# A change to a kernel

A Trainium2 kernel in Tile for eight cores. Each change is traced through the code before it is run; then its result is given, and at the end why.

## The inputs

From the reference program:

~~~python
D_MODEL = 1024
BATCH = 1
SEQ = 256
DEPTH = 2
HEAD_DIM = 64
N_HEADS_SB = 8
N_HEADS_RET = 8
N_HEADS_SWA = 16
N_KV_SWA = 4
WINDOW = 128
Q_BLOCK = 128
RET_CHUNK = 128
ROPE_THETA = 10000.0
N_GROUPS = 4
EXPERTS_PER_GROUP = 8
N_EXPERTS = N_GROUPS * EXPERTS_PER_GROUP
TOP_K_IN_GROUP = 2
D_EXPERT = 512
MOE_BLOCK = 256
EPS = 1e-6
W_SB = N_HEADS_SB * HEAD_DIM
W_RET = N_HEADS_RET * HEAD_DIM
IN_AB = 3 * W_SB + 4 * W_RET
OUT_AB = W_SB + W_RET
W_Q_SWA = N_HEADS_SWA * HEAD_DIM
W_KV_SWA = N_KV_SWA * HEAD_DIM
IN_C = W_Q_SWA + 2 * W_KV_SWA
N_EVEN = (DEPTH + 1) // 2
N_ODD = DEPTH // 2
kernel_name = 'hybrid_sb_retnet_swa_hmoe'
_drawn_inputs = setup_float32
def setup_float32(seed: int = 0) -> dict:
    key = jax.random.key(0)
    ks = jax.random.split(key, 20)
    f32 = jnp.float32
    nrm = lambda k, shape, fan_in: jax.random.normal(k, shape, f32) * (fan_in ** -0.5)
    return {
        'x': jax.random.normal(ks[0], (BATCH, SEQ, D_MODEL), f32),
        'attn_norm_g': 1.0 + 0.02 * jax.random.normal(ks[1], (DEPTH, D_MODEL), f32),
        'ffn_norm_g': 1.0 + 0.02 * jax.random.normal(ks[2], (DEPTH, D_MODEL), f32),
        'w_in_ab': nrm(ks[3], (N_EVEN, D_MODEL, IN_AB), D_MODEL),
        'w_out_ab': nrm(ks[4], (N_EVEN, OUT_AB, D_MODEL), OUT_AB),
        'ret_gn_g': 1.0 + 0.02 * jax.random.normal(ks[5], (N_EVEN, W_RET), f32),
        'w_in_c': nrm(ks[6], (N_ODD, D_MODEL, IN_C), D_MODEL),
        'b_in_c': 0.02 * jax.random.normal(ks[7], (N_ODD, IN_C), f32),
        'sinks': 0.5 * jax.random.normal(ks[8], (N_ODD, N_HEADS_SWA), f32),
        'w_out_c': nrm(ks[9], (N_ODD, W_Q_SWA, D_MODEL), W_Q_SWA),
        'b_out_c': 0.02 * jax.random.normal(ks[10], (N_ODD, D_MODEL), f32),
        'w_group': nrm(ks[11], (DEPTH, D_MODEL, N_GROUPS), D_MODEL),
        'w_expert_router': nrm(ks[12], (DEPTH, D_MODEL, N_EXPERTS), D_MODEL),
        'w_gate': nrm(ks[13], (DEPTH, N_EXPERTS, D_MODEL, D_EXPERT), D_MODEL),
        'w_up': nrm(ks[14], (DEPTH, N_EXPERTS, D_MODEL, D_EXPERT), D_MODEL),
        'w_down': nrm(ks[15], (DEPTH, N_EXPERTS, D_EXPERT, D_MODEL), D_EXPERT),
        'final_norm_g': 1.0 + 0.02 * jax.random.normal(ks[16], (D_MODEL,), f32),
    }
def setup_float32(seed=0):
    import zlib
    import numpy as np
    out = dict(_drawn_inputs(seed))
    spreads = {}
    factors = {'sinks': 4.896, 'final_norm_g': 2.864}
    for name, (base, spread) in spreads.items():
        noise = np.random.default_rng([zlib.crc32(name.encode()), seed]).standard_normal(out[name].shape)
        drawn = base * np.exp(spread * noise) if base else spread * noise
        out[name] = __import__('jax').numpy.asarray(drawn.astype(out[name].dtype))
    for name, factor in factors.items():
        out[name] = (out[name] * factor).astype(out[name].dtype)
    return out
def setup_inputs():
    return {k: jnp.asarray(v).astype(jnp.bfloat16) for k, v in setup_float32(0).items()}
~~~

## The kernel

This version passes the check below.

~~~python
import numpy as np
import ml_dtypes
from concourse import mybir
import concourse.bass as bass
AL = ("core_a", "core_b", "hbm")
BF = mybir.dt.bfloat16
F32 = mybir.dt.float32
F16 = mybir.dt.float16
AF = mybir.ActivationFunctionType
OP = mybir.AluOpType
AX = mybir.AxisListType
ALL = [list(range(8))]
NEG = -1.0e30
EPS = 1e-6
NBUF = 28
FLIGHT = 3
EXTRA_ENGINES = (mybir.EngineType.PE, mybir.EngineType.Activation, mybir.EngineType.DVE, mybir.EngineType.Pool,
                 mybir.EngineType.SP)
def input_shard_spec():
    return {
        "w_gate": (None, AL, None, None),
        "w_up": (None, AL, None, None),
        "w_down": (None, AL, None, None),
        "w_out_c": (None, AL, None),
    }
def _tables():
    P = 128
    i = np.arange(P)
    ident = np.eye(P)
    negu = np.where(i[:, None] >= i[None, :], -1.0, 0.0)
    lstrict = np.where(i[:, None] < i[None, :], 1.0, 0.0)
    perm = np.zeros((P, P))
    for o in range(P):
        b, r = divmod(o, 64)
        if r < 32:
            perm[b * 64 + r + 32, o] = -1.0
        else:
            perm[b * 64 + r - 32, o] = 1.0
    iota1 = np.broadcast_to(np.arange(1, 33)[None, :], (P, 32))
    strict = np.where(i[:, None] < i[None, :], 0.0, NEG)
    zero = np.zeros((P, P))
    sbmask = np.concatenate([strict, zero, strict], 1)
    causal = np.where(i[None, :] <= i[:, None], 0.0, NEG)
    prev = np.where(i[None, :] > i[:, None], 0.0, NEG)
    swmask = np.concatenate([causal, prev, causal], 1)
    pos = np.arange(256, dtype=np.float64)
    inv = 10000.0 ** (-np.arange(0, 64, 2, dtype=np.float64) / 64)
    ang = pos[:, None] * inv[None, :]
    cos = np.tile(np.cos(ang).T, (4, 1))
    sin = np.tile(np.sin(ang).T, (4, 1))
    blk = np.zeros((P, P))
    blk[64:, 64:] = 1.0 / 64
    tokid = i // 32 % 2 * 16 + i % 16
    same = (tokid[:, None] == tokid[None, :]) * 1.0
    tsel = (tokid[:, None] == np.arange(32)[None, :]) * 1.0
    e4 = np.zeros((P, P))
    for j in range(4):
        e4[j] = (i // 64 * 2 + i // 16 % 2 == j) * 1.0
    parts = [("ident", ident), ("negu", negu), ("lstrict", lstrict), ("perm", perm),
             ("iota1", iota1), ("sbmask", sbmask), ("swmask", swmask), ("blk", blk), ("same", same), ("tsel", tsel), ("e4", e4)]
    offs, o = {}, 0
    for n, a in parts:
        offs[n] = (o, a.shape[1])
        o += a.shape[1]
    tab = np.concatenate([a for _, a in parts], 1).astype(ml_dtypes.bfloat16)
    tab16 = np.concatenate([ident, cos, sin], 1).astype(np.float16)
    dec = np.zeros((8, P, 384))
    for h in range(8):
        lg = np.log(1.0 - 2.0 ** (-5.0 - h))
        q = np.arange(256)
        d0 = q[None, :] - i[:, None]
        dd = np.where(d0 >= 0, np.exp(lg * np.maximum(d0, 0)), 0.0)
        dec[h] = np.concatenate([dd, dd[:, :128]], 1)
    return tab, offs, dec.reshape(8 * P, 384).astype(np.float16), tab16
def kernel(tc, ins, outs):
    nc = tc.nc
    tab_np, offs, dec_np, t16_np = _tables()
    t16_d = nc.inline_tensor(t16_np, name="ctab16")
    tab_d = nc.inline_tensor(tab_np, name="ctab")
    dec_d = nc.inline_tensor(dec_np, name="cdec")
    sync_dep = mybir.DependencyInfo(mybir.DependencyClass.Sync, mybir.DependencyReason.DATA)
    V, S, G, T = nc.vector, nc.scalar, nc.gpsimd, nc.tensor
    with tc.sbuf_pool(name="cst", bufs=1) as cst, tc.sbuf_pool(name="wk", bufs=1) as wk_, \
         tc.sbuf_pool(name="ring", bufs=NBUF) as ring, tc.psum_pool(name="ps", bufs=8) as psp:
        def bank(shape, dt=F32):
            return psp.tile(shape, dt, name="bank", tag="bank")
        def after(a_, b_):
            tc.add_manual_dep(a_.ins, b_.ins.name, sync_dep, reason="order on the engine")
        class WK:
            def tile(self, shape, dt, name, tag=None, **kw):
                n = int(np.prod(shape[1:])) * (4 if dt == F32 else 2)
                if tag is not None:
                    return wk_.tile(shape, dt, name=name, tag=tag)
                if n <= 256:
                    return wk_.tile(shape, dt, name=name)
                if n <= 1024:
                    return wk_.tile(shape, dt, name=name, tag="t1", bufs=12)
                if n <= 2048:
                    return wk_.tile(shape, dt, name=name, tag="t2", bufs=7)
                return wk_.tile(shape, dt, name=name, tag="t4", bufs=2)
        wk = WK()
        pid = nc.sync.partition_id()
        pida = nc.scalar.partition_id()
        pidg = nc.gpsimd.partition_id()
        tab = cst.tile([128, tab_np.shape[1]], BF, name="tab")
        S.preload_act_table_set("natural_log_exp_and_others")
        nc.scalar.dma_start(out=tab[:, 0:128], in_=tab_d[:, 0:128])
        ra = cst.tile([8, 128], BF, name="ra")
        nc.scalar.dma_start(out=ra[:], in_=ins["attn_norm_g"][0].rearrange("(k p) -> k p", p=128))
        gnb = cst.tile([128, 1], BF, name="gnb")
        nc.scalar.dma_start(out=gnb[64:128, :], in_=ins["ret_gn_g"][0, bass.ds(pida * 64, 64)].rearrange("(p o) -> p o", o=1))
        x_sb = ring.tile([128, 2, 1024], BF, name="x_sb", tag="wp")
        xv = ins["x"][0].rearrange("(n p) d -> p n d", p=128)
        nc.sync.dma_start(out=x_sb[:, 0], in_=xv[:, 0])
        nc.scalar.dma_start(out=x_sb[:, 1], in_=xv[:, 1])
        win = [ring.tile([128, 8, 4 - i, 64], BF, name=f"win{i}", tag="wp") for i in range(2)]
        wv = ins["w_in_ab"][0].rearrange("(k p) (s h e) -> p k s h e", p=128, s=7, h=8)
        for s_, slot in ((0, 0), (3, 1), (1, 2), (4, 3), (2, 4), (5, 5), (6, 6)):
            nc.sync.dma_start(out=win[slot // 4][:, :, slot % 4].unsqueeze(2), in_=wv[:, :, s_, bass.ds(pid, 1), :])
        nc.sync.dma_start(out=tab[:, 128:], in_=tab_d[:, 128:])
        t16 = cst.tile([128, 640], F16, name="t16")
        nc.sync.dma_start(out=t16[:], in_=t16_d[:, :])
        id16, cosv, sinv = t16[:, 0:128], t16[:, 128:384], t16[:, 384:640]
        dec = cst.tile([128, 384], F16, name="dec")
        nc.sync.dma_start(out=dec[:], in_=dec_d[bass.ds(pid * 128, 128), :])
        wo = cst.tile([128, 1024], BF, name="wo")
        nc.sync.dma_start(out=wo[0:64, :], in_=ins["w_out_ab"][0, bass.ds(pid * 64, 64), :])
        nc.sync.dma_start(out=wo[64:128, :], in_=ins["w_out_ab"][0, bass.ds(pid * 64 + 512, 64), :])
        def C(n):
            o, w = offs[n]
            return tab[:, o:o + w]
        ident = C("ident")
        rows = cst.tile([64, 128], BF, name="rows")
        V.memset(rows[:], 0.0)
        G.dma_start(out=rows[16:32, :], in_=ins["ffn_norm_g"][:, :].rearrange("l (k p) -> (l k) p", p=128))
        xo = cst.tile([128, 256], BF, name="xo")
        for hf in range(2):
            for n in range(2):
                for j in range(2):
                    o_, c_ = 64 * hf + 32 * n + 16 * j, 512 * hf + 256 * j
                    G.dma_start(out=xo[o_:o_ + 16, :], in_=ins["x"][0, bass.ds(pidg * 16 + 128 * n, 16), c_:c_ + 256])
        rq = cst.tile([4, 5, 256], BF, name="rq")
        for v, src in enumerate((ins["ffn_norm_g"][0], ins["attn_norm_g"][1], ins["ffn_norm_g"][1], ins["final_norm_g"][:], ins["b_out_c"][0])):
            G.dma_start(out=rq[:, v], in_=src.rearrange("(j c) -> j c", j=4))
        G.dma_start(out=rows[48:49, :], in_=ins["b_in_c"][:, bass.ds(pidg * 128, 128)])
        kvg = pidg // 2
        G.dma_start(out=rows[49:50, 0:64], in_=ins["b_in_c"][:, bass.ds(kvg * 64 + 1024, 64)])
        G.dma_start(out=rows[49:50, 64:128], in_=ins["b_in_c"][:, bass.ds(kvg * 64 + 1024, 64)])
        bv = cst.tile([1, 64], BF, name="bv")
        G.dma_start(out=bv[:], in_=ins["b_in_c"][:, bass.ds(kvg * 64 + 1280, 64)])
        sinkb = cst.tile([128, 2], BF, name="sinkb")
        G.dma_start(out=sinkb[:], in_=ins["sinks"][0, bass.ds(pidg * 2, 2)].partition_broadcast(128))
        wrb = cst.tile([128, 2, 8, 36], BF, name="wrb")
        epsb = cst.tile([128, 1], F32, name="epsb")
        V.memset(epsb[:], EPS)
        onesb = cst.tile([128, 128], BF, name="onesb")
        V.memset(onesb[:], 1.0)
        ones32 = cst.tile([128, 128], F32, name="ones32")
        V.memset(ones32[:], 1.0)
        negones = cst.tile([128, 128], BF, name="negones")
        V.memset(negones[:], -1.0)
        def rsqrt(out, in_, scale, tmp):
            S.activation(tmp, in_, AF.Ln, bias=epsb[0:in_.shape[0]] if in_.shape[0] < 128 else epsb[:], scale=scale)
            S.activation(out, tmp, AF.Exp, scale=-0.5)
        wpieces = {}
        stream = []
        def queued(d, gate=None):
            if len(stream) >= FLIGHT:
                tc.add_manual_dep(d.ins, stream[-FLIGHT].ins.name, sync_dep, reason="limit weight DMAs in flight")
            if gate is not None:
                after(d, gate)
            stream.append(d)
        def load_piece(l, mat, a, b, gate=None, es=(0, 4)):
            if (l, mat, a, b) not in wpieces:
                wpieces[(l, mat, a, b)] = ring.tile([128, 4, 512], BF, name="wp", tag="wp")
            t = wpieces[(l, mat, a, b)]
            es = slice(*es)
            if mat == "d":
                src = ins["w_down"][l].rearrange("e (k p) (h f) -> p k h e f", p=128, h=2)[:, a, b]
            else:
                src = ins["w_gate" if mat == "g" else "w_up"][l].rearrange("e (k p) f -> p k e f", p=128)[:, a]
            queued(nc.sync.dma_start(out=t[:, es], in_=src[:, es]), gate)
        hT = ring.tile([128, 8, 256], F16, name="hT", tag="wp")
        wqc = cst.tile([128, 8, 128], BF, name="wqc")
        wkc = cst.tile([128, 8, 2, 64], BF, name="wkc")
        wvc = cst.tile([128, 8, 64], BF, name="wvc")
        woc = cst.tile([128, 1024], BF, name="woc")
        kv = pid // 2
        wgn = cst.tile([8, 2, 512], BF, name="wgn")
        def load_router():
            nc.sync.dma_start(out=wgn[:], in_=ins["w_group"].rearrange("l (k p) g -> k l (p g)", k=8))
            for l in range(2):
                nc.sync.dma_start(out=wrb[:, l, :, 4:36], in_=ins["w_expert_router"][l].rearrange("(k p) g -> p k g", p=128))
        wcv = ins["w_in_c"][0].rearrange("(k p) c -> p k c", p=128)
        def load_cq():
            queued(nc.sync.dma_start(out=wqc[:], in_=wcv[:, :, bass.ds(pid * 128, 128)]))
        def load_ckv():
            queued(nc.sync.dma_start(out=wkc[:, :, 0, :], in_=wcv[:, :, bass.ds(kv * 64 + 1024, 64)]))
            queued(nc.sync.dma_start(out=wvc[:], in_=wcv[:, :, bass.ds(kv * 64 + 1280, 64)]))
        def load_woc():
            queued(nc.sync.dma_start(out=woc[:], in_=ins["w_out_c"][0]))
        plan = []
        for l in range(2):
            for m_ in "gu":
                plan += [(l, m_, k, 0) for k in range(8)]
            plan += [(l, "d", fc, h_) for h_ in range(2) for fc in range(4)]
        def loads(n, gate=None):
            for _ in range(n):
                if plan:
                    p_ = plan.pop(0)
                    load_piece(*p_, gate=gate, es=(2, 4) if p_ in wpieces else (0, 4))
        loads(4)
        load_router()
        loads(7)
        pva = bank([128, 8], BF)
        T.transpose(pva[:], ra[:], ident[0:8, 0:8])
        gac = cst.tile([128, 8], F32, name="gac")
        V.tensor_copy(gac[:], pva[:])
        ss = wk.tile([128, 2], F32, name="ss")
        junk = wk.tile([128, 1024], BF, name="junk", tag="rcv")
        rs = wk.tile([128, 2], F32, name="rs")
        ms = wk.tile([128, 2], F32, name="ms")
        gat = gac[:].unsqueeze(2)
        for n in range(2):
            pt = bank([128, 8, 128], BF)
            for k in range(8):
                T.transpose(pt[:, k], x_sb[:, n, k * 128:(k + 1) * 128], ident)
            V.tensor_tensor(hT[:, 0:5, n * 128:(n + 1) * 128], pt[:, 0:5], gat[:, 0:5].to_broadcast([128, 5, 128]), op=OP.mult)
            for k in range(5, 8):
                S.activation(hT[:, k, n * 128:(n + 1) * 128], pt[:, k], AF.Copy, scale=gac[:, k:k + 1])
        for n in range(2):
            S.activation(junk[:], x_sb[:, n], AF.Square, accum_out=ss[:, n:n + 1])
        rsqrt(rs[:], ss[:], 1.0 / 1024, ms[:])
        dg = wk.tile([128, 2, 128], F32, name="dg")
        for n in range(2):
            V.tensor_scalar_mul(dg[:, n], ident, rs[:, n:n + 1])
        prb = bank([128, 256])
        T.matmul(prb[:], lhsT=ones32[:], rhs=dg[:].rearrange("p n c -> p (n c)"), start=True, stop=True)
        rb = wk.tile([128, 256], F32, name="rb")
        S.activation(rb[:], prb[:], AF.Copy)
        pqk = bank([128, 2, 256])
        for gi in range(2):
            for k in range(8):
                T.matmul(pqk[:, gi], lhsT=win[0][:, k, 2 * gi:2 * gi + 2], rhs=hT[:, k], start=(k == 0), stop=(k == 7))
        qkb = wk.tile([128, 2, 256], F16, name="qkb")
        V.scalar_tensor_tensor(qkb[:, 0], pqk[:, 0], 0.125, rb[:], op0=OP.mult, op1=OP.mult)
        V.tensor_tensor(qkb[:, 1], pqk[:, 1], rb[:], op=OP.mult)
        qs = qkb[0:64, 0]
        pvv = bank([128, 2, 2, 64])
        for n in range(2):
            for k in range(8):
                T.matmul(pvv[:, n], lhsT=hT[:, k, n * 128:(n + 1) * 128], rhs=win[1][:, k, 0:2], start=(k == 0), stop=(k == 7))
        pg = bank([128, 256])
        for k in range(8):
            last_mm = T.matmul(pg[64:128, :], lhsT=win[1][:, k, 2, :], rhs=hT[:, k], start=(k == 0), stop=(k == 7))
        gnf = cst.tile([128, 1], F32, name="gnf")
        G.tensor_copy(gnf[64:128, :], gnb[64:128, :])
        pz = bank([128, 384])
        T.matmul(pz[:], lhsT=ident, rhs=C("sbmask"), start=True, stop=False)
        T.matmul(pz[:, 0:256], lhsT=qkb[0:64, 1, 0:128], rhs=qs, start=False, stop=False)
        T.matmul(pz[:, 256:384], lhsT=qkb[0:64, 1, 128:256], rhs=qs[:, 128:256], start=False, stop=True)
        zc = wk.tile([128, 384], F32, name="zc")
        V.tensor_scalar_min(zc[:], pz[:], 40.0)
        ze = wk.tile([128, 384], F32, name="ze")
        S.activation(ze[:], zc[:], AF.Exp)
        zl = wk.tile([128, 384], F32, name="zl")
        S.activation(zl[:], ze[:], AF.Ln, bias=1.0)
        sp = wk.tile([128, 384], F16, name="sp")
        V.tensor_tensor(sp[:], zl[:], pz[:], op=OP.max)
        T.matmul(pz[:, 0:256], lhsT=C("negu"), rhs=sp[:, 0:256], start=False, stop=False, skip_group_check=True)
        T.matmul(pz[:, 128:256], lhsT=negones[:], rhs=sp[:, 256:384], start=False, stop=False, skip_group_check=True)
        T.matmul(pz[:, 256:384], lhsT=C("negu"), rhs=sp[:, 256:384], start=False, stop=True, skip_group_check=True)
        wz = wk.tile([128, 384], F16, name="wz")
        S.activation(wz[:], pz[:], AF.Exp)
        va = wk.tile([128, 2, 64], F16, name="va")
        vr = wk.tile([128, 2, 64], F16, name="vr")
        vmean = wk.tile([128, 2], F32, name="vmean")
        V.tensor_reduce(vmean[:], pvv[:, :, 1, :], axis=AX.X, op=OP.add)
        vms = wk.tile([128, 2], F32, name="vms")
        V.tensor_scalar_mul(vms[:], vmean[:], 1.0 / 64)
        for n in range(2):
            S.activation(va[:, n], pvv[:, n, 0, :], AF.Copy, scale=rs[:, n:n + 1])
            V.tensor_scalar(vr[:, n], pvv[:, n, 1, :], vms[:, n:n + 1], rs[:, n:n + 1], op0=OP.subtract, op1=OP.mult)
        prot = bank([128, 2, 256])
        T.matmul(prot[64:128], lhsT=C("perm")[64:128, 64:128], rhs=qkb[64:128], start=True, stop=True)
        t1 = wk.tile([128, 2, 256], F16, name="t1")
        V.tensor_tensor(t1[64:128], qkb[64:128], cosv[64:128].unsqueeze(1).to_broadcast([64, 2, 256]), op=OP.mult)
        t2 = wk.tile([128, 2, 256], F16, name="t2")
        V.tensor_tensor(t2[64:128], prot[64:128], sinv[64:128].unsqueeze(1).to_broadcast([64, 2, 256]), op=OP.mult)
        qkr = wk.tile([128, 2, 256], F16, name="qkr")
        V.tensor_tensor(qkr[64:128], t1[64:128], t2[64:128], op=OP.add)
        pi = bank([128, 384])
        T.matmul(pi[:, 0:256], lhsT=qkr[64:128, 1, 0:128], rhs=qkr[64:128, 0], start=True, stop=True)
        T.matmul(pi[:, 256:384], lhsT=qkr[64:128, 1, 128:256], rhs=qkr[64:128, 0, 128:256], start=True, stop=True)
        ar = wk.tile([128, 384], F16, name="ar")
        V.tensor_tensor(ar[:], pi[:], dec[:], op=OP.mult)
        po = bank([128, 256])
        T.matmul(po[64:128, :], lhsT=vr[:, 0], rhs=ar[:, 0:256], start=True, stop=False)
        T.matmul(po[64:128, 128:256], lhsT=vr[:, 1], rhs=ar[:, 256:384], start=False, stop=True)
        poa = bank([128, 256])
        T.matmul(poa[0:64, :], lhsT=va[:, 0], rhs=wz[:, 0:256], start=True, stop=False)
        last_pv = T.matmul(poa[0:64, 128:256], lhsT=va[:, 1], rhs=wz[:, 256:384], start=False, stop=True)
        gg = wk.tile([128, 256], F32, name="gg")
        V.tensor_tensor(gg[64:128], pg[64:128], rb[64:128], op=OP.mult)
        gc = wk.tile([128, 256], F32, name="gc")
        V.tensor_scalar_max(gc[64:128], gg[64:128], -40.0)
        ge = wk.tile([128, 256], F32, name="ge")
        S.activation(ge[64:128], gc[64:128], AF.Exp, scale=-1.0)
        gl = wk.tile([128, 256], F32, name="gl")
        S.activation(gl[64:128], ge[64:128], AF.Ln, bias=1.0)
        gr_ = wk.tile([128, 256], F32, name="gr_")
        S.activation(gr_[64:128], gl[64:128], AF.Exp, scale=-1.0)
        gs = wk.tile([128, 256], F32, name="gs")
        V.scalar_tensor_tensor(gs[64:128], gg[64:128], gnf[64:128, :], gr_[64:128], op0=OP.mult, op1=OP.mult)
        sq = wk.tile([128, 256], BF, name="sq")
        S.activation(sq[64:128], po[64:128], AF.Square)
        pvr = bank([128, 256])
        T.matmul(pvr[64:128], lhsT=C("blk")[64:128, 64:128], rhs=sq[64:128], start=True, stop=True)
        vv = wk.tile([128, 256], F32, name="vv")
        rv = wk.tile([128, 256], F32, name="rv")
        S.activation(vv[64:128], pvr[64:128], AF.Ln, bias=epsb[64:128])
        S.activation(rv[64:128], vv[64:128], AF.Exp, scale=-0.5)
        gs2 = wk.tile([128, 256], F32, name="gs2")
        V.tensor_tensor(gs2[64:128], gs[64:128], rv[64:128], op=OP.mult)
        cat = wk.tile([128, 256], F16, name="cat")
        V.tensor_tensor(cat[64:128], po[64:128], gs2[64:128], op=OP.mult)
        S.activation(cat[0:64], poa[0:64], AF.Copy)
        pv = bank([128, 64], BF)
        tp_ = T.transpose(pv[:], rows[:], ident[0:64, 0:64])
        after(tp_, last_pv)
        cols = cst.tile([128, 64], F32, name="cols")
        V.tensor_copy(cols[:], pv[:])
        prq = [bank([128, 2, 256]) for _ in range(3)]
        gq = cst.tile([128, 5, 256], BF, name="gq")
        for v in range(5):
            T.matmul(prq[v // 2][:, v % 2], lhsT=C("e4")[0:4, :], rhs=rq[:, v], start=True, stop=True)
        for v in range(3):
            S.activation(gq[:, 2 * v:min(2 * v + 2, 5)], prq[v][:, 0:(2 if v < 2 else 1)], AF.Copy)
        h_own = cst.tile([128, 256], F32, name="h_own0")
        G.tensor_copy(h_own[:], xo[:])
        same32 = cst.tile([128, 128], F32, name="same32")
        G.tensor_scalar_mul(same32[:], C("same"), 1.0 / 1024)
        tsel32 = cst.tile([128, 32], F32, name="tsel32")
        G.tensor_copy(tsel32[:], C("tsel"))
        id32 = cst.tile([128, 128], F32, name="id32")
        G.tensor_copy(id32[:], ident)
        pwg = bank([128, 2, 4, 8], BF)
        for l in range(2):
            wgv = wgn[:, l].rearrange("k (p g) -> k g p", g=4)
            for g_ in range(4):
                after(T.transpose(pwg[:, l, g_], wgv[:, g_], ident[0:8, 0:8]), last_pv)
        V.tensor_copy(wrb[:, :, :, 0:4], pwg[:].rearrange("p l g k -> p l k g"))
        wrg = cst.tile([128, 2, 8, 36], F32, name="wrg")
        for l in range(2):
            G.tensor_tensor(wrg[:, l], wrb[:, l], cols[:, 16 + 8 * l:24 + 8 * l].unsqueeze(2).to_broadcast([128, 8, 36]), op=OP.mult)
        def feed(where, gate):
            if where == "ao0":
                loads(3, gate)
                load_ckv()
            elif where == "mask0":
                loads(10, gate)
                load_cq()
                load_woc()
            elif where == "moe0":
                loads(3, gate)
                load_piece(*plan[0], gate=gate, es=(0, 2))
            elif where == "at1":
                loads(10, gate)
            elif where == "ao1":
                loads(3, gate)
                load_piece(*plan[0], gate=gate, es=(0, 2))
            elif where == "mask1":
                loads(24, gate)
        def reduce_scatter(part_fn, name, res):
            rcv = wk.tile([128, 8, 256], F16, name="rcv_" + name, tag="rcv")
            snds = []
            for hf in range(2):
                snd = wk.tile([128, 2, 512], F16, name=f"snd{hf}_" + name, tag=f"snd{hf}")
                mm, bs, add = part_fn(hf)
                if add is None:
                    V.tensor_copy(snd[:, 0], bs[0][:])
                else:
                    V.tensor_tensor(snd[:, 0], bs[0][:], add, op=OP.add)
                ev = S.activation(snd[:, 1], bs[1][:], AF.Copy)
                snds.append(snd)
            feed(name, ev)
            acc = bank([128, 256])
            after(T.matmul(acc[:], lhsT=id32[:], rhs=res[:], start=True, stop=False, skip_group_check=True), mm)
            with tc.collective(replica_groups=ALL, shared_outs=[rcv[:]], sems=2) as cc:
                incs = [cc.remote_dma_broadcast_einops(rcv[64 * hf:64 * hf + 64], snds[hf][:], remote_sem=cc.sems[hf],
                                                       rearrange="R (S q) n (j c) -> S (n j q) R c", sizes={"q": 16, "j": 2})
                        for hf in range(2)]
                for hf in range(2):
                    cc.wait_inc(cc.sems[hf], incs[hf], acquire=[rcv[64 * hf:64 * hf + 64]])
            for hf in range(2):
                hs_ = slice(64 * hf, 64 * hf + 64)
                for R in range(8):
                    T.matmul(acc[hs_], lhsT=id16[hs_, hs_], rhs=rcv[hs_, R], start=False, stop=(R == 7), skip_group_check=True)
            return acc
        def attn_out(w, name, res):
            def fo(hf):
                bs = [bank([128, 512]) for _ in range(2)]
                for n in range(2):
                    mm = T.matmul(bs[n][:], lhsT=cat[:, n * 128:(n + 1) * 128], rhs=w[:, hf * 512:(hf + 1) * 512], start=True, stop=True)
                return mm, bs, None
            return reduce_scatter(fo, name, res)
        def norm_q(h, v, name, dt=F16):
            jk = wk.tile([128, 256], BF, name="jk_" + name)
            sq_ = wk.tile([128, 1], F32, name="sq_" + name)
            S.activation(jk[:], h[:], AF.Square, accum_out=sq_[:])
            pss = bank([128, 1])
            T.matmul(pss[:], lhsT=same32[:], rhs=sq_[:], start=True, stop=True)
            rstd = wk.tile([128, 1], F32, name="rstd_" + name)
            vs = wk.tile([128, 1], F32, name="vs_" + name)
            rsqrt(rstd[:], pss[:], 1.0, vs[:])
            xn = wk.tile([128, 256], dt, name="xn_" + name)
            V.scalar_tensor_tensor(xn[:], h[:], rstd[:], gq[:, v], op0=OP.mult, op1=OP.mult)
            return xn, sq_
        GATHER = "R (h n j q) c -> S (R q) h n j c"
        ones_f = cst.tile([128, 1], F16, name="ones_f")
        G.memset(ones_f[:], 1.0)
        def extra_round(l, f, pos, gt, ext):
            V.tensor_scalar_add(pos[:], pos[:], -32.0)
            sel = wk.tile([128, 2, 4, 32], F16, name=f"xsel{l}", tag="xsel")
            V.tensor_tensor(sel[:], pos[:].unsqueeze(3).to_broadcast([128, 2, 4, 32]),
                            C("iota1").unsqueeze(1).unsqueeze(1).to_broadcast([128, 2, 4, 32]), op=OP.is_equal)
            xg = wk.tile([128, 8, 128], F16, name=f"xxg{l}", tag="xg")
            for half in range(2):
                b = bank([128, 4, 128])
                for kk in range(4):
                    k = half * 4 + kk
                    for n in range(2):
                        T.matmul(b[:, kk], lhsT=f[:, k // 4, n, k // 2 % 2, k % 2 * 128:k % 2 * 128 + 128], rhs=sel[:, n],
                                 start=(n == 0), stop=(n == 1))
                V.tensor_copy(xg[:, 4 * half:4 * half + 4], b[:])
            gu = []
            for m_ in "gu":
                b = bank([128, 512])
                for k in range(8):
                    for j in range(4):
                        T.matmul(b[32 * j:32 * j + 32], lhsT=xg[:, k, 32 * j:32 * j + 32], rhs=wpieces[(l, m_, k, 0)][:, j],
                                 start=(k == 0), stop=(k == 7), tile_position=(0, 32 * j))
                gu.append(b)
            hs = wk.tile([128, 512], F16, name=f"xhs{l}", tag="xhs")
            S.activation(hs[:], gu[0][:], AF.Silu)
            hh = wk.tile([128, 512], F16, name=f"xhh{l}", tag="xhh")
            V.tensor_tensor(hh[:], hs[:], gu[1][:], op=OP.mult)
            pht = bank([128, 4, 128], F16)
            for c in range(4):
                T.transpose(pht[:, c], hh[:, c * 128:(c + 1) * 128], id16)
            hTt = wk.tile([128, 4, 128], F16, name=f"xhT{l}", tag="xhT")
            V.tensor_copy(hTt[:], pht[:])
            sw = wk.tile([128, 2, 4, 32], F16, name=f"xsw{l}", tag="xsw")
            V.tensor_tensor(sw[:], sel[:], gt[:].unsqueeze(3).to_broadcast([128, 2, 4, 32]), op=OP.mult)
            pst = bank([128, 2, 128], F16)
            for n in range(2):
                T.transpose(pst[:, n], sw[:, n], id16)
            swT = wk.tile([128, 256], F16, name=f"xswT{l}", tag="xswT")
            V.tensor_copy(swT[:], pst[:].rearrange("c n q -> c (n q)"))
            for half in range(2):
                py = bank([128, 512])
                for fc in range(4):
                    for j in range(4):
                        T.matmul(py[32 * j:32 * j + 32], lhsT=hTt[:, fc, 32 * j:32 * j + 32],
                                 rhs=wpieces[(l, "d", fc, half)][:, j], start=(fc == 0), stop=(fc == 3), tile_position=(0, 32 * j))
                ysb = wk.tile([128, 512], F16, name=f"xys{l}{half}", tag="xhh")
                V.tensor_copy(ysb[:], py[:])
                for n in range(2):
                    b = bank([128, 512])
                    T.matmul(b[:], lhsT=swT[:, n * 128:(n + 1) * 128], rhs=ysb[:], start=True, stop=True)
                    ex = ext[:, n, half * 512:(half + 1) * 512]
                    V.tensor_tensor(ex, b[:], ex, op=OP.add)
        def moe(l, h, h_sb):
            ext = wk.tile([128, 2, 1024], F16, name=f"ext{l}", tag="ext")
            z_ = G.memset(ext[:], 0.0)
            if l == 1:
                after(z_, at1_ev)
            def t(shape, nm, dt=F32):
                return wk.tile(shape, dt, name=f"{nm}{l}")
            pht_ = bank([128, 2, 128])
            for i in range(2):
                T.transpose(pht_[:, i], h_sb[:, i * 128:(i + 1) * 128], id32[:])
            hr_T = t([128, 2, 2, 2, 32], "hrT")
            for i in range(2):
                V.tensor_copy(hr_T[:, i].rearrange("p h j (n q) -> p h j n q", n=2),
                              pht_[:, i].rearrange("p (h n j q) -> p h j n q", h=2, n=2, j=2))
            pl = bank([32, 64])
            for m in range(8):
                T.matmul(pl[:, 0:36], lhsT=hr_T[:, m % 2, m // 4, m // 2 % 2], rhs=wrg[:, l, m], start=(m == 0), stop=(m == 7))
            xn, sqs = norm_q(h, 2 * l, f"moe{l}")
            f = wk.tile([128, 2, 2, 2, 256], F16, name=f"f{l}", tag="f")
            mk = wk.tile([128, 2, 4], F16, name=f"mk{l}")
            gt = wk.tile([128, 2, 4], F32, name=f"gt{l}")
            gm = wk.tile([32, 32], F32, name=f"gm{l}")
            prt = bank([32, 1])
            T.matmul(prt[:], lhsT=tsel32[:], rhs=sqs[:], start=True, stop=True)
            rtok_ = t([32, 2], "rtok")
            rsqrt(rtok_[:, 0:1], prt[:], 1.0 / 1024, rtok_[:, 1:2])
            rtok = rtok_[:, 0:1]
            L = t([32, 36], "L")
            V.tensor_copy(L[:], pl[:, 0:36])
            gmax = t([32, 1], "gmax")
            V.tensor_reduce(gmax[:], L[:, 0:4], axis=AX.X, op=OP.max)
            ohb = t([32, 4], "ohb")
            V.tensor_scalar(ohb[:], L[:, 0:4], gmax[:], NEG, op0=OP.is_lt, op1=OP.mult)
            lem = t([32, 32], "lem")
            V.tensor_tensor(lem[:].rearrange("t (g e) -> t g e", g=4), L[:, 4:36].rearrange("t (g e) -> t g e", g=4),
                            ohb[:].unsqueeze(2).to_broadcast([32, 4, 8]), op=OP.add)
            m8 = t([32, 8], "m8")
            feed(f"mask{l}", V.max(m8[:], lem[:]))
            mown = t([32, 32], "mown", F16)
            V.tensor_scalar(mown[:], lem[:], m8[:, 1:2], None, op0=OP.is_ge)
            nb = t([32, 2], "nb")
            V.scalar_tensor_tensor(nb[:, 0:1], gmax[:], -1.0, rtok, op0=OP.mult, op1=OP.mult)
            V.scalar_tensor_tensor(nb[:, 1:2], m8[:, 0:1], -1.0, rtok, op0=OP.mult, op1=OP.mult)
            ge_ = t([32, 4], "ge")
            gsum = t([32, 1], "gsum")
            S.activation(ge_[:], L[:, 0:4], AF.Exp, bias=nb[:, 0:1], scale=rtok, accum_out=gsum[:])
            ee = t([32, 32], "ee")
            S.activation(ee[:], lem[:], AF.Exp, bias=nb[:, 1:2], scale=rtok)
            em = t([32, 32], "em")
            es = t([32, 1], "es")
            V.scalar_tensor_tensor(em[:], lem[:], m8[:, 1:2], ee[:], op0=OP.is_ge, op1=OP.mult, accum_out=es[:])
            den = t([32, 1], "den")
            V.tensor_tensor(den[:], es[:], gsum[:], op=OP.mult)
            rec = t([32, 1], "rec")
            V.reciprocal(rec[:], den[:])
            V.tensor_scalar_mul(gm[:], em[:], rec[:])
            with tc.collective(replica_groups=ALL, shared_outs=[f[:], mk[:], gt[:]], sems=3) as cc:
                r0, r1, r2 = cc.sems
                i0 = cc.remote_dma_broadcast_einops(f[:], xn[:], remote_sem=r0, repeat=GATHER, sizes={"q": 16, "j": 2, "h": 2})
                i1 = cc.remote_dma_broadcast_einops(mk[:], mown[:], remote_sem=r1, rearrange="R (n q) (S e) -> S (R q) n e",
                                                    sizes={"q": 16, "e": 4})
                i2 = cc.remote_dma_broadcast_einops(gt[:], gm[:], remote_sem=r2, rearrange="R (n q) (S e) -> S (R q) n e",
                                                    sizes={"q": 16, "e": 4})
                cc.wait_inc(r1, i1, acquire=[mk[:]])
                cc.wait_inc(r0, i0, acquire=[f[:]])
                cc.wait_inc(r2, i2, acquire=[gt[:]])
            msk = mk
            pp = bank([128, 2, 4])
            T.matmul(pp[:], lhsT=C("lstrict"), rhs=msk[:], start=True, stop=False)
            T.matmul(pp[:, 1], lhsT=onesb[:], rhs=msk[:, 0], start=False, stop=True)
            pos = t([128, 2, 4], "pos")
            V.scalar_tensor_tensor(pos[:], pp[:], 1.0, msk[:], op0=OP.add, op1=OP.mult)
            sel = t([128, 2, 4, 32], "sel", F16)
            V.tensor_tensor(sel[:], pos[:].unsqueeze(3).to_broadcast([128, 2, 4, 32]),
                            C("iota1").unsqueeze(1).unsqueeze(1).to_broadcast([128, 2, 4, 32]), op=OP.is_equal)
            pc = bank([1, 4])
            for n in range(2):
                T.matmul(pc[:], lhsT=ones_f[:, 0:1], rhs=msk[:, n], start=(n == 0), stop=(n == 1))
            cm = t([1, 2], "cm")
            V.tensor_reduce(cm[:, 0:1], pc[:], axis=AX.X, op=OP.max)
            V.tensor_scalar(cm[:, 1:2], cm[:, 0:1], 1.0 / 32, -1.0 / 32 - 0.484375, op0=OP.mult, op1=OP.add)
            V.tensor_scalar_max(cm[:, 1:2], cm[:, 1:2], 0.0)
            nri = wk.tile([1, 1], mybir.dt.int32, name=f"nri{l}")
            V.tensor_copy(nri[:], cm[:, 1:2])
            nr = nc.values_load(nri[0:1, 0:1], engines=EXTRA_ENGINES, min_val=0, max_val=7)
            with tc.If(nr > 0):
                with tc.For_i(0, nr, 1):
                    extra_round(l, f, pos, gt, ext)
            xg = wk.tile([128, 8, 128], F16, name=f"xg{l}", tag="xg")
            for half in range(2):
                b = bank([128, 4, 128])
                for kk in range(4):
                    k = half * 4 + kk
                    for n in range(2):
                        T.matmul(b[:, kk], lhsT=f[:, k // 4, n, k // 2 % 2, k % 2 * 128:k % 2 * 128 + 128], rhs=sel[:, n], start=(n == 0), stop=(n == 1))
                if half == 0:
                    xg_ev = V.tensor_copy(xg[:, 0:4], b[:])
                else:
                    S.activation(xg[:, 4:8], b[:], AF.Copy)
            hgp = bank([128, 512])
            for k in range(8):
                for j in range(4):
                    T.matmul(hgp[32 * j:32 * j + 32], lhsT=xg[:, k, 32 * j:32 * j + 32], rhs=wpieces[(l, "g", k, 0)][:, j],
                             start=(k == 0), stop=(k == 7), tile_position=(0, 32 * j))
            hup = bank([128, 512])
            for k in range(8):
                for j in range(4):
                    up_last = T.matmul(hup[32 * j:32 * j + 32], lhsT=xg[:, k, 32 * j:32 * j + 32], rhs=wpieces[(l, "u", k, 0)][:, j],
                             start=(k == 0), stop=(k == 7), tile_position=(0, 32 * j))
            sw = t([128, 2, 4, 32], "sw", F16)
            after(V.tensor_tensor(sw[:], sel[:], gt[:].unsqueeze(3).to_broadcast([128, 2, 4, 32]), op=OP.mult), xg_ev)
            pst = bank([128, 2, 128], F16)
            for n in range(2):
                after(T.transpose(pst[:, n], sw[:, n], id16), up_last)
            swT = t([128, 256], "swT", F16)
            V.tensor_copy(swT[:], pst[:].rearrange("c n q -> c (n q)"))
            hs = t([128, 512], "hs")
            si = S.activation(hs[:], hgp[:], AF.Silu)
            after(S.preload_act_table_set("natural_log_exp_and_others"), si)
            hh = t([128, 512], "hh", F16)
            V.tensor_tensor(hh[:], hs[:], hup[:], op=OP.mult)
            hTt = t([128, 4, 128], "hTt", F16)
            for c2 in range(2):
                pht = bank([128, 2, 128], F16)
                for c in range(2):
                    T.transpose(pht[:, c], hh[:, (2 * c2 + c) * 128:(2 * c2 + c + 1) * 128], id16)
                if c2 == 0:
                    V.tensor_copy(hTt[:, 0:2], pht[:])
                else:
                    S.activation(hTt[:, 2:4], pht[:], AF.Copy)
            ysb = t([128, 2, 512], "ysb", F16)
            bs4 = [[bank([128, 512]) for _ in range(2)] for _ in range(2)]
            for half in range(2):
                T.matmul(bs4[half][1][:], lhsT=id16, rhs=ext[:, 1, half * 512:(half + 1) * 512], start=True, stop=False)
            def down(half, fcs, py):
                for fc in fcs:
                    for c2 in range(2):
                        for j in range(4):
                            mm = T.matmul(py[c2][32 * j:32 * j + 32], lhsT=hTt[:, fc, 32 * j:32 * j + 32],
                                          rhs=wpieces[(l, "d", fc, half)][:, j, 256 * c2:256 * c2 + 256],
                                          start=(fc == 0), stop=(fc == 3), tile_position=(0, 32 * j))
                            if half == 1 and fc == 3 and c2 == 0 and j == 0:
                                after(mm, comb0)
                return mm
            def ysb_out(half, py):
                V.tensor_copy(ysb[:, half, 0:256], py[0][:])
                S.activation(ysb[:, half, 256:512], py[1][:], AF.Copy)
            def combine(half):
                for n in range(2):
                    mm = T.matmul(bs4[half][n][:], lhsT=swT[:, n * 128:(n + 1) * 128], rhs=ysb[:, half], start=(n == 0), stop=True)
                    if half == 0 and n == 0:
                        after(mm, down_a)
                return mm
            py0 = [bank([128, 256]) for _ in range(2)]
            down(0, range(4), py0)
            ysb_out(0, py0)
            py1 = [bank([128, 256]) for _ in range(2)]
            down_a = down(1, range(3), py1)
            comb0 = combine(0)
            down(1, [3], py1)
            def fcomb(half):
                if half == 1:
                    ysb_out(1, py1)
                    mm = combine(1)
                else:
                    mm = comb0
                return mm, bs4[half], ext[:, 0, half * 512:(half + 1) * 512]
            return reduce_scatter(fcomb, f"moe{l}", h_sb)
        acc = attn_out(wo, "ao0", h_own)
        h1 = cst.tile([128, 256], F32, name="h1")
        V.tensor_copy(h1[:], acc[:])
        acc = moe(0, acc, h1)
        h2 = cst.tile([128, 256], F32, name="h2")
        h2_add = V.tensor_copy(h2[:], acc[:])
        h2b = cst.tile([128, 256], F32, name="h2b")
        G.tensor_tensor(h2b[:], h2[:], gq[:, 4], op=OP.add)
        after(V.tensor_copy(wkc[:, :, 1, :], wkc[:, :, 0, :]), h2_add)
        xn, _ = norm_q(acc, 1, "at1")
        pxt = bank([128, 2, 128], F16)
        for i in range(2):
            T.transpose(pxt[:, i], xn[:, i * 128:(i + 1) * 128], id16)
        xnT = wk.tile([128, 4, 2, 32], F16, name="xnT")
        for n in range(2):
            ev = V.tensor_copy(xnT[:].rearrange("p (h j) i (q n) -> p n h j i q", n=2, h=2)[:, n],
                          pxt[:].rearrange("p i (h n j q) -> p n h j i q", h=2, n=2, j=2)[:, n])
        feed("at1", ev)
        at1_ev = ev
        hT = wk.tile([128, 8, 8, 32], F16, name="hT1")
        with tc.collective(replica_groups=ALL, shared_outs=[hT[:]], sems=1) as cc:
            (r,) = cc.sems
            inc = cc.remote_dma_broadcast_einops(hT[:], xnT[:].rearrange("p k i t -> p (k i) t"), remote_sem=r,
                                                 repeat="R p m t -> S p m R t")
            cc.wait_inc(r, inc, acquire=[hT[:]])
        hTv = hT[:].rearrange("p m r (q n) -> p m n (r q)", n=2)
        pqk = bank([128, 2, 256])
        for k in range(8):
            T.matmul(pqk[:, 0], lhsT=wqc[:, k], rhs=hTv[:, k], start=(k == 0), stop=(k == 7))
        for k in range(8):
            T.matmul(pqk[:, 1], lhsT=wkc[:, k], rhs=hTv[:, k], start=(k == 0), stop=(k == 7))
        pvv = bank([128, 2, 64])
        for n in range(2):
            for k in range(8):
                T.matmul(pvv[:, n], lhsT=hTv[:, k, n], rhs=wvc[:, k], start=(k == 0), stop=False)
            T.matmul(pvv[:, n], lhsT=onesb[:][0:1, :], rhs=bv[:], start=False, stop=True)
        qkb = wk.tile([128, 2, 256], F16, name="qkb1")
        S.activation(qkb[:, 0], pqk[:, 0], AF.Identity, bias=cols[:, 48:49])
        V.tensor_scalar_add(qkb[:, 1], pqk[:, 1], cols[:, 49:50])
        vc = wk.tile([128, 2, 64], F16, name="vc")
        S.activation(vc[:], pvv[:], AF.Copy)
        prot = bank([128, 2, 256])
        T.matmul(prot[:], lhsT=C("perm"), rhs=qkb[:], start=True, stop=True)
        t1 = wk.tile([128, 2, 256], F16, name="t1c")
        V.tensor_tensor(t1[:], qkb[:], cosv.unsqueeze(1).to_broadcast([128, 2, 256]), op=OP.mult)
        t2 = wk.tile([128, 2, 256], F16, name="t2c")
        V.tensor_tensor(t2[:], prot[:], sinv.unsqueeze(1).to_broadcast([128, 2, 256]), op=OP.mult)
        qkr = wk.tile([128, 2, 256], F16, name="qkrc")
        V.tensor_tensor(qkr[:], t1[:], t2[:], op=OP.add)
        sinkf = wk.tile([128, 2], F32, name="sinkf")
        G.tensor_copy(sinkf[:], sinkb[:])
        nsk = wk.tile([128, 2], F32, name="nsk")
        G.tensor_scalar_mul(nsk[:], sinkf[:], -1.0)
        cat = wk.tile([128, 256], F16, name="catc")
        po = bank([128, 256])
        pT = wk.tile([128, 6, 128], F16, name="pT")
        sls = (slice(0, 128), slice(128, 384))
        ps, mx, nneg, esk, psm, dn, rdn, pex, pno = ([None] * 2 for _ in range(9))
        for h in range(2):
            hp = slice(64 * h, 64 * h + 64)
            ps[h] = bank([128, 384])
            T.matmul(ps[h][:], lhsT=ident, rhs=C("swmask"), start=True, stop=False)
            T.matmul(ps[h][:, 0:128], lhsT=qkr[hp, 0, 0:128], rhs=qkr[hp, 1, 0:128], start=False, stop=False)
            T.matmul(ps[h][:, 128:384], lhsT=qkr[hp, 0, 128:256], rhs=qkr[hp, 1, :], start=False, stop=True)
            mx[h], nneg[h], esk[h], psm[h], dn[h], rdn[h] = (wk.tile([128, 2], F32, name=f"{nm_}{h}")
                                                             for nm_ in ("mx", "nneg", "esk", "psm", "dn", "rdn"))
            pex[h] = wk.tile([128, 384], F16, name=f"pex{h}")
            pno[h] = wk.tile([128, 384], F16, name=f"pno{h}")
        for h in range(2):
            V.tensor_reduce(mx[h][:, 0:1], ps[h][:, 0:128], axis=AX.X, op=OP.max)
            V.tensor_reduce(mx[h][:, 1:2], ps[h][:, 128:384], axis=AX.X, op=OP.max)
            V.tensor_scalar(nneg[h][:], mx[h][:], -0.125, nsk[:, h:h + 1], op0=OP.mult, op1=OP.min)
            S.activation(esk[h][:], nneg[h][:], AF.Exp, bias=sinkf[:, h:h + 1])
            for n in range(2):
                S.activation(pex[h][:, sls[n]], ps[h][:, sls[n]], AF.Exp, bias=nneg[h][:, n:n + 1], scale=0.125,
                             accum_out=psm[h][:, n:n + 1])
        for h in range(2):
            V.tensor_tensor(dn[h][:], psm[h][:], esk[h][:], op=OP.add)
            V.reciprocal(rdn[h][:], dn[h][:])
            for n in range(2):
                V.tensor_scalar_mul(pno[h][:, sls[n]], pex[h][:, sls[n]], rdn[h][:, n:n + 1])
            ptr = bank([128, 3, 128], F16)
            for c in range(3):
                T.transpose(ptr[:, c], pno[h][:, c * 128:(c + 1) * 128], id16)
            if h == 0:
                S.activation(pT[:, 0:3], ptr[:], AF.Copy)
            else:
                V.tensor_copy(pT[:, 3:6], ptr[:])
        for h in range(2):
            o = po[64 * h:64 * h + 64]
            T.matmul(o[:, 0:128], lhsT=vc[:, 0], rhs=pT[:, 3 * h], start=True, stop=True)
            T.matmul(o[:, 128:256], lhsT=vc[:, 0], rhs=pT[:, 3 * h + 1], start=True, stop=False)
            T.matmul(o[:, 128:256], lhsT=vc[:, 1], rhs=pT[:, 3 * h + 2], start=False, stop=True)
        V.tensor_copy(cat[:], po[:])
        acc = attn_out(woc, "ao1", h2b)
        h3 = cst.tile([128, 256], F32, name="h3")
        V.tensor_copy(h3[:], acc[:])
        acc = moe(1, acc, h3)
        xn, _ = norm_q(acc, 3, "fin", BF)
        f = [wk.tile([128, 2, 2, 256], BF, name=f"ffin{h}", tag=f"snd{h}") for h in range(2)]
        with tc.collective(replica_groups=ALL, shared_outs=[f[0][:], f[1][:]], sems=2) as cc:
            incs = [cc.remote_dma_broadcast_einops(f[h][:], xn[64 * h:64 * h + 64], remote_sem=cc.sems[h],
                                                   repeat="R (n j q) c -> S (R q) n j c", sizes={"q": 16, "j": 2}) for h in range(2)]
            for h in range(2):
                cc.wait_inc(cc.sems[h], incs[h], acquire=[f[h][:]])
        ov = outs[0][0].rearrange("(n p) (h d) -> p n h d", p=128, h=2)
        for i, eng in ((0, nc.sync), (1, nc.sync)):
            eng.dma_start(out=ov[:, :, i], in_=f[i][:].rearrange("p n j c -> p n (j c)"))
~~~

## The check

Each version is built for the chip and then run in the instruction-level simulator with its race detector on. The run must end, and the outputs must be finite and agree with the reference within bounds. A version can fail by a data race, a semaphore race, a deadlock, NaN or inf, wrong values, a read of memory that it has not written, or a refusal by the build. The simulator fills memory that was never written with NaN and refuses most reads of bytes that still belong to an earlier tile. Tile gives a tile its slot at its first write; tiles of one tag take their slots in the order in which the code first writes them, while other ready work may be reordered; a deadlock over slots is found when the kernel is built. The race detector takes semaphore waits and drains, with what follows from them, as order. Queue order serves between TensorE's matmuls and transposes, except in the row-tile case below; on another engine it does not order a compute instruction's write after an earlier compute instruction's read, whatever the distance. It also counts as data races, when nothing orders them, two engines on one PSUM bank and 32-partition quadrant, reads included; two matmuls from different row tiles of one tiling mode into one bank and quadrant; and two Pool instructions in which different Q7 cores both read or both write the same 16 partitions, the cores being counted from each operand's start partition. A wait on an engine's compute instruction covers its earlier compute instructions. Most reads of SBUF or PSUM bytes last written under another tensor's name are refused, padding included.

## Change 1, to the kernel above

~~~diff
--- before.py
+++ after.py
@@ -94,7 +94,7 @@
                 if n <= 256:
                     return wk_.tile(shape, dt, name=name)
                 if n <= 1024:
-                    return wk_.tile(shape, dt, name=name, tag="t1", bufs=12)
+                    return wk_.tile(shape, dt, name=name, tag="t1", bufs=11)
                 if n <= 2048:
                     return wk_.tile(shape, dt, name=name, tag="t2", bufs=7)
                 return wk_.tile(shape, dt, name=name, tag="t4", bufs=2)
@@ -404,6 +404,13 @@
                     mm = T.matmul(bs[n][:], lhsT=cat[:, n * 128:(n + 1) * 128], rhs=w[:, hf * 512:(hf + 1) * 512], start=True, stop=True)
                 return mm, bs, None
             return reduce_scatter(fo, name, res)
+        def warm(n, first):
+            b = bank([128, 512])
+            for i_ in range(n):
+                mm = T.matmul(b[:], lhsT=ident, rhs=tab[:, 128:640], start=True, stop=True)
+                if i_ == 0:
+                    after(mm, first)
+            return mm
         def norm_q(h, v, name, dt=F16):
             jk = wk.tile([128, 256], BF, name="jk_" + name)
             sq_ = wk.tile([128, 1], F32, name="sq_" + name)
@@ -424,7 +431,7 @@
             sel = wk.tile([128, 2, 4, 32], F16, name=f"xsel{l}", tag="xsel")
             V.tensor_tensor(sel[:], pos[:].unsqueeze(3).to_broadcast([128, 2, 4, 32]),
                             C("iota1").unsqueeze(1).unsqueeze(1).to_broadcast([128, 2, 4, 32]), op=OP.is_equal)
-            xg = wk.tile([128, 8, 128], F16, name=f"xxg{l}", tag="xg")
+            xg = wk.tile([128, 8, 128], F16, name=f"xxg{l}", tag="xxg")
             for half in range(2):
                 b = bank([128, 4, 128])
                 for kk in range(4):
@@ -486,7 +493,7 @@
                               pht_[:, i].rearrange("p (h n j q) -> p h j n q", h=2, n=2, j=2))
             pl = bank([32, 64])
             for m in range(8):
-                T.matmul(pl[:, 0:36], lhsT=hr_T[:, m % 2, m // 4, m // 2 % 2], rhs=wrg[:, l, m], start=(m == 0), stop=(m == 7))
+                lg_mm = T.matmul(pl[:, 0:36], lhsT=hr_T[:, m % 2, m // 4, m // 2 % 2], rhs=wrg[:, l, m], start=(m == 0), stop=(m == 7))
             xn, sqs = norm_q(h, 2 * l, f"moe{l}")
             f = wk.tile([128, 2, 2, 2, 256], F16, name=f"f{l}", tag="f")
             mk = wk.tile([128, 2, 4], F16, name=f"mk{l}")
@@ -538,7 +545,8 @@
                 cc.wait_inc(r2, i2, acquire=[gt[:]])
             msk = mk
             pp = bank([128, 2, 4])
-            T.matmul(pp[:], lhsT=C("lstrict"), rhs=msk[:], start=True, stop=False)
+            wm = warm(6, lg_mm)
+            after(T.matmul(pp[:], lhsT=C("lstrict"), rhs=msk[:], start=True, stop=False), wm)
             T.matmul(pp[:, 1], lhsT=onesb[:], rhs=msk[:, 0], start=False, stop=True)
             pos = t([128, 2, 4], "pos")
             V.scalar_tensor_tensor(pos[:], pp[:], 1.0, msk[:], op0=OP.add, op1=OP.mult)
@@ -554,21 +562,23 @@
             V.tensor_scalar_max(cm[:, 1:2], cm[:, 1:2], 0.0)
             nri = wk.tile([1, 1], mybir.dt.int32, name=f"nri{l}")
             V.tensor_copy(nri[:], cm[:, 1:2])
-            nr = nc.values_load(nri[0:1, 0:1], engines=EXTRA_ENGINES, min_val=0, max_val=7)
-            with tc.If(nr > 0):
-                with tc.For_i(0, nr, 1):
-                    extra_round(l, f, pos, gt, ext)
             xg = wk.tile([128, 8, 128], F16, name=f"xg{l}", tag="xg")
             for half in range(2):
                 b = bank([128, 4, 128])
                 for kk in range(4):
                     k = half * 4 + kk
                     for n in range(2):
-                        T.matmul(b[:, kk], lhsT=f[:, k // 4, n, k // 2 % 2, k % 2 * 128:k % 2 * 128 + 128], rhs=sel[:, n], start=(n == 0), stop=(n == 1))
+                        gather_mm = T.matmul(b[:, kk], lhsT=f[:, k // 4, n, k // 2 % 2, k % 2 * 128:k % 2 * 128 + 128], rhs=sel[:, n], start=(n == 0), stop=(n == 1))
                 if half == 0:
                     xg_ev = V.tensor_copy(xg[:, 0:4], b[:])
                 else:
                     S.activation(xg[:, 4:8], b[:], AF.Copy)
+            lds, (nr,) = nc.values_load_multi_w_load_instructions(nri[0:1, 0:1], engines=EXTRA_ENGINES, min_val=0, max_val=7)
+            for ld in lds:
+                after(ld, gather_mm)
+            with tc.If(nr > 0):
+                with tc.For_i(0, nr, 1):
+                    extra_round(l, f, pos, gt, ext)
             hgp = bank([128, 512])
             for k in range(8):
                 for j in range(4):
~~~

### Trace

1. The hunks in order.
 - The `t1` tag goes from `bufs=12` to `bufs=11`.
 - `warm(n, first)` is added: one `bank` tile [128,512] F32, `n` matmuls of `ident` by `tab[:, 128:640]`, the first ordered after `first`.
 - In `extra_round`, `xg` moves from tag `"xg"` to the new tag `"xxg"`.
 - The router matmul result is named `lg_mm`.
 - `wm = warm(6, lg_mm)` is added, and the first `pp` matmul is ordered after `wm`.
 - The load of `nr` and the `If`/`For_i` move from before the gather to after it. The loads come from `values_load_multi_w_load_instructions`, each ordered after `gather_mm`.

2. Can 11 slots of `t1` deadlock? A slot is held from first write to last access, so the live set in code order matters.
 - Opening phase: `dg` (1024 B), `rb`, `qkb`, `sp` (768), `wz`, `t1`, `t2`, `qkr`, `ar`, `gg`, `gc`, `ge`, `gl`, `gr_`, `gs`, `sq`, `vv`, `rv`, `gs2`, `cat`. At `sp` the live tiles are `rb`, `qkb`, `sp`. At `qkr` they are `rb`, `wz`, `t1`, `t2`, `qkr`, so 5. At `gs` they are `gg`, `gr_`, `gs`, and `rb` was last read at `gg`. At the end only `cat` lasts, until `attn_out`.
 - Each MoE: `hrT`, `jk_`, `xn_`, then `sel`, `sw`, `swT`, `hh`, `hTt`. At most about 5 are live.
 - At most about 6 are live.
 A deadlock would need a reader that waits on a first write more than ten tiles later. The manual orders touching these tiles, such as `after(V.tensor_tensor(sw[:] ...), xg_ev)` and `after(T.transpose(pst[:, n] ...), up_last)`, all point backwards in the code. Eleven slots are enough.

3. Space: `xxg` adds 2048 B and `t1` gives back 1024 B, so the sum is formed, with small tiles padded to 32 B.
 - `cst`: `tab` 1728 columns = 3456; with `t16` 1280, `dec` 768, `wo` 2048, `rq` 2560, `wrb` 1152, `wqc` 2048, `wkc` 2048, `wvc` 1024, `woc` 2048, `wgn` 2048, `gq` 2560, `wrg` 2304, the five F32 [128,256] residual tiles 5120, and the remaining small tables, 34240 in all.
 - `ring`: 28 × 4096 = 114688.
 - `wk` sized tags: 11×1024 + 7×2048 + 2×4096 = 33792.
 - `wk` named tags: `rcv` 4096, `snd0`/`snd1` 4096, `xsel` 512, `xg` 2048, `xxg` 2048, `xhs`/`xhh`/`xhT` 3072, `xsw`/`xswT` 1024, `ext` 4096, `f` 4096 = 25088.
 - `wk` small tiles under their own names: about 4192, of which 1216 per MoE layer.
 The total is 212000 B. The Trainium skill's SBUF page gives about 208 KiB usable after the DMA scratch. The margin is about 800 B; twelve slots would have given 213024. It fits, narrowly.

4. `warm`'s operands. `tab` is BF16 and 1728 columns wide, so 128:640 exists. `tab[:, 0:128]` and `tab[:, 128:]` are both DMA-written at the start under the same name. The output is 512 fp32 columns, exactly one 2 KiB bank as the skill's PSUM page allows. The range includes 96 columns of `sbmask` with -1e30, but an identity product keeps them finite. Nothing reads the result. Six `start=True` writes to one bank come from one engine with the full array, not different row tiles, so queue order serves.

5. Is the slot order of `bank` upset, since `pp = bank([128, 2, 4])` is called before `warm`? The slot comes at first write. The code writes `warm`'s bank first, then `pp`, and `after(..., wm)` points the same way. `lg_mm` is earlier still. Tiles written just before are `pht_`, `pl`, `pss`, `prt`; their readers (`hr_T`, `L`, the two `rsqrt` calls) do not depend on `warm` or `pp`. The incoming `acc` is read by `tensor_copy` and `norm_q`, equally independent. Eight slots do not jam. The earlier tenant's ScalarE or VectorE readers must release a slot before the PE writes it, and Tile places that wait, so no bank collision follows.

6. The gather now runs before the `If`. It reads `f` and `sel`. `sel` is made from `pos` before `extra_round` does `V.tensor_scalar_add(pos[:], pos[:], -32.0)`, so the main round still sees the undecremented positions. `f` is only read in both places.

7. Could `extra_round` clobber `xg`? The main `xg` is now live from before the `If` until `hup`. Under the shared one-buffer tag a round could not have obtained its slot. The line `tag="xxg"` separates them. The other round tags (`xsel`, `xhs`, `xhh`, `xhT`, `xsw`, `xswT`) have no main-path tenant. `ext` is read only after the `If`, by the `bs4` matmuls and the final add.

8. PSUM across the `If`. The two gather banks are drained by `V.tensor_copy(xg[:, 0:4], b[:])` and `S.activation(xg[:, 4:8], ...)` without needing anything from the `If`. `pp` and `pc` are consumed by `pos` and `cm`. `hgp`, `hup` and `bs4` start after it. A round holds its two `gu` banks plus a few short-lived ones, under eight.

9. The loads. All five engines read `nri`, written by `V.tensor_copy(nri[:], cm[:, 1:2])`, and each waits on `gather_mm`. Does `gather_mm` need anything behind those loads? It needs `f`, `sel` and a bank; the second half's slot comes from earlier tiles already consumed. SP blocks there longer, but the layer's gate, up and down pieces are queued by `feed("mask0")` or `feed("mask1")` and earlier, before the loads. No cycle appears. The loader's body is not printed; its unpacking `lds, (nr,)` and `.ins` on each load are used as written.

10. Manual orders over the block boundary: `after(sw, xg_ev)` now starts before the `If` and ends after it, a backward edge. ScalarE's table state after a round's Silu concerns later activations; the Trainium skill says the back end places a load before every activation that needs one.

11. Weighing. The arithmetic is unchanged, with the main gather and optional rounds merely reordered. The riskiest new access is the round's own gather buffer being written while `xg` is live, closed by `tag="xxg"`. The tightest point is space, about 800 B under the limit. Remaining doubt lies in that margin and the unseen loader. The forecast is that the version passes.

Verdict before the run: it passes the check (chance of passing: 87 in 100).

### Result

The version passed the check.

## Why change 1 passed

A near version deadlocked:

~~~text
concourse.bass_interp.DeadlockException: Deadlock detected!
Core 0, ins I-553, InstMatmult from kernel.py::548 deadlocked waiting for instruction I-560, InstMatmult from kernel.py::410 to start in instruction I-553
Core 0, ins I-555, InstMatmult from kernel.py::410 deadlocked waiting for instruction I-553, InstMatmult from kernel.py::548 to start in instruction I-555
Core 0, ins I-556, InstMatmult from kernel.py::410 deadlocked waiting for instruction I-555, InstMatmult from kernel.py::410 to start in instruction I-556
Core 0, ins I-556, InstMatmult from kernel.py::410 deadlocked waiting for instruction I-553, InstMatmult from kernel.py::548 to start in instruction I-556
[cut]
~~~

From that version to this one:

~~~diff
--- before.py
+++ after.py
@@ -546,5 +546,6 @@
             msk = mk
             pp = bank([128, 2, 4])
-            after(T.matmul(pp[:], lhsT=C("lstrict"), rhs=msk[:], start=True, stop=False), warm(6, lg_mm))
+            wm = warm(6, lg_mm)
+            after(T.matmul(pp[:], lhsT=C("lstrict"), rhs=msk[:], start=True, stop=False), wm)
             T.matmul(pp[:, 1], lhsT=onesb[:], rhs=msk[:, 0], start=False, stop=True)
             pos = t([128, 2, 4], "pos")
~~~

It could most easily have broken at the new order between the `pp` matmul and the warm-up matmuls on the same engine. `wm = warm(6, lg_mm)` is a statement of its own, so all six are issued before `T.matmul(pp[:], lhsT=C("lstrict"), ...)`, and `after(..., wm)` points back to earlier TensorE work.

The near version wrote `after(T.matmul(pp[:], ...), warm(6, lg_mm))`. Python evaluates arguments left to right, so the `pp` matmul was issued first, yet ordered after the last warm-up matmul. In the message I-553, the `pp` matmul, waits for I-560 to start; I-555 waits for I-553, and I-556 for I-555 and I-553. I-555 to I-560 are six ids, likely the six warm-up matmuls. Tiles of one tag take their slots in the order in which the code first writes them, and there `pp`'s `bank` tile was written first, so the warm-up matmuls come after the `pp` matmul, which is itself held for the last of them. The cycle comes from the code; the printed message shows I-553 waiting for I-560 and I-555 and I-556 waiting for I-553, and what I-560 itself waits for is in the part cut.

The other narrow place is space: `xxg` costs 2048 B and `bufs=11` returns 1024 B. The sum is 212000 B against about 208 KiB; with twelve buffers it would be 213024 B.

On a chip. No chip run of this version is shown, and a pass in the simulator leaves that open.

The trace in hindsight. Step 5 decided it: "The code writes `warm`'s bank first, then `pp`, and `after(..., wm)` points the same way". It argued from slots, and that same order of first writes is what removes the near version's cycle.

Step 3 is false in one count: "of which 1216 per MoE layer". The layer has eighteen 32 B tiles, four of 128 B, `mown` 64 B and `L` padded to 160 B, 1312 B together. Its 4192 B total is right (1568 + 2 × 1312), so the 212000 B sum stands. Step 7's "`ext` is read only after the `If`" holds for the main path only: a round inside the `If` reads it too, in `V.tensor_tensor(ex, b[:], ex, op=OP.add)`, which does no harm.

The pass settles both doubts of step 11, the margin and the unprinted loader, as far as build and simulator reach. Step 9 rested on that loader.

To carry over. When a call adding a manual order takes instruction-making calls as its arguments, work out which is issued first: where each writes a new tile of one tag, as here of `bank`, the instruction made to wait must be issued after the one it waits for.
